# A change to a kernel

A Trainium2 kernel in Tile. Each change is traced through the code before it is run; then its result is given, and at the end why.

## The inputs

From the reference program:

~~~python
D_MODEL = 1024
BATCH = 1
SEQ = 128
DEPTH = 2
DEC_BATCH = 1
DEC_SEQ = 256
PAST_LEN = 128
GRID_W = 64
N_S5_LAYERS = (DEPTH + 1) // 2
N_RET_LAYERS = DEPTH // 2
S5_WIDTH = D_MODEL // 2
CONV_WIDTH = D_MODEL - S5_WIDTH
S5_GROUP_CH = 16
S5_GROUPS = S5_WIDTH // S5_GROUP_CH
S5_STATE = 64
CONV_K = 3
HY_IN = S5_WIDTH + 3 * CONV_WIDTH
HY_MIX = S5_WIDTH + CONV_WIDTH
RET_HEADS = 8
RET_DK = D_MODEL // RET_HEADS
RET_DV = 2 * RET_DK
RET_QK = RET_HEADS * RET_DK
RET_V = RET_HEADS * RET_DV
RET_IN = 2 * RET_QK + 2 * RET_V
RET_CHUNK = 128
ROPE_BASE = 10000.0
MLP_HIDDEN = 4 * D_MODEL
N_MOD = 6
EPS = 1e-6
kernel_name = 'hybrid_s5_conv_retention_diffusion_step'
F32 = jnp.float32
~~~

The reference program's inputs, by name, type and shape:

~~~text
x_prompt: float32 [1, 128, 1024]
x_sample: float32 [1, 256, 1024]
state_s5_re: float32 [1, 1, 2, 32, 64]
state_s5_im: float32 [1, 1, 2, 32, 64]
state_ret: float32 [1, 1, 2, 8, 128, 256]
c: float32 [1, 1024]
c_ctx: float32 [1024]
norm1_w: float32 [2, 1024]
norm2_w: float32 [2, 1024]
ada_w: float32 [2, 1024, 6144]
ada_b: float32 [2, 6144]
hy_in_w: float32 [1, 1024, 2048]
hy_out_w: float32 [1, 1024, 1024]
s5_lam_re: float32 [1, 2, 32, 64]
s5_lam_im: float32 [1, 2, 32, 64]
s5_log_step: float32 [1, 2, 32]
s5_b_re: float32 [1, 2, 32, 64, 16]
s5_b_im: float32 [1, 2, 32, 64, 16]
s5_c_re: float32 [1, 2, 32, 16, 64]
s5_c_im: float32 [1, 2, 32, 16, 64]
s5_d: float32 [1, 512]
s5_glu_w: float32 [1, 512, 512]
s5_glu_b: float32 [1, 512]
conv_w: float32 [1, 3, 512]
conv_b: float32 [1, 512]
ret_in_w: float32 [1, 1024, 6144]
ret_out_w: float32 [1, 2048, 1024]
ret_gamma_logit: float32 [1, 2, 8]
ret_gn_w: float32 [1, 2048]
mlp_w1: float32 [2, 1024, 4096]
mlp_w2: float32 [2, 4096, 1024]
final_norm_w: float32 [1024]
~~~

## The kernel

This version passes the check below. Parts that the changes do not touch are left out, as marked.

~~~python
import math
from contextlib import ExitStack, nullcontext
import numpy as np
import concourse.bass as bass
import concourse.tile as tile
from concourse import mybir
F32 = mybir.dt.float32
F32R = mybir.dt.float32r
I32 = mybir.dt.int32
AF = mybir.ActivationFunctionType
ALU = mybir.AluOpType
MUL, ADD, SUB = ALU.mult, ALU.add, ALU.subtract
D = 1024
T = 384
NH = 8
DK = 128
DV = 256
EPS = 1e-6
RS = -1.0 / 8192
MAGIC = 12582912.0
LN2_HI = 0.693359375
LN2_LO = -2.12194440e-4
TWO_PI = 2.0 * math.pi
# ... lines 24 to 26 left out
STATE = 64
SEG = 32 * STATE
import itertools
STREAMS = (("ada0", 16), ("u", 4), ("conv", 12), ("ada1", 24), ("glu", 2), ("hyo", 8),
           ("mlp0", 64), ("rin", 48), ("rout", 16), ("mlp1", 64))
def sub_ap(t, offset, dims, p0=0, pn=128):
    base = t[p0:p0 + pn]
    ap0 = list(base.ap)[0]
    return bass.AP(tensor=base.tensor, offset=base.offset + offset, ap=[list(ap0)] + dims)
def drain(g):
    while True:
        try:
            next(g)
        except StopIteration as e:
            return e.value
def turns(a, b):
    while True:
        next(b, None)
        try:
            yield next(a)
        except StopIteration as e:
            for _ in b:
                pass
            return e.value
class Trunk:
    def __init__(self, tc, a, o, es, dbg=None):
        self.tc, self.nc, self.a, self.o, self.es, self.dbg = tc, tc.nc, a, o, es, dbg or {}
        pool = lambda **k: es.enter_context(tc.tile_pool(**k))
# ... lines 55 to 57 left out
        self.ps = pool(name="ps", bufs=1, space=bass.MemoryType.PSUM)
        self.at = {}
# ... lines 60 to 66 left out
    def name(self, s):
        self.uid += 1
        return f"{s}_{self.uid}"
    def ct(self, shape, dt=F32, nm="c"):
        n = self.name(nm)
        return self.cst.tile(shape, dt, name=n, tag=n)
    def unit(self, dt=F32, nm="u", tag="t", width=T):
        tag = tag if tag in self.ubufs else "u"
        return self.up.tile([128, T], dt, name=self.name(nm), tag=tag, bufs=self.ubufs[tag])[:, :width]
    def bank(self, tag="mm"):
        return self.ps.tile([128, 512], F32, name=self.name(tag), tag=tag,
                            bufs={"mm": 4, "aux": 3, "ada": 1}[tag])
    def dump(self, nm, ap):
        if nm in self.dbg:
            self.nc.sync.dma_start(self.dbg[nm], ap)
    @staticmethod
    def lat(t):
        return t.rearrange("p (b c) -> p b c", b=3)[:, 0::2, :]
    @staticmethod
    def lat2(t):
        return t.rearrange("p (b c) -> p b c", b=2)
    @property
    def halves(self):
        return (1, self.lat), (0, lambda t: t[:, 128:256])
    def wraw(self, stream, pool=None, nb=3):
        w = (pool or self.wp).tile([128, 1024], F32, name=self.name("w"), tag="w", bufs=nb)
        self.nc.sync.dma_start(w, self.a["wts"][self.at[stream]])
        self.at[stream] += 1
        return w
    def wchunk(self, stream, k, lo="dve", **kw):
        return self.wsplit(self.wraw(stream), k, lo, **kw)
    def wsplit(self, w, k, lo, pin=lambda i: i):
        nc = self.nc
        hi = self.wp.tile([128, 1024], F32R, name=self.name("wh"), tag="wh", bufs=2)
        lw = self.wp.tile([128, 1024], F32R, name=self.name("wl"), tag="wl", bufs=2)
        pin(nc.scalar.activation(hi, w, AF.Copy))
        (nc.gpsimd if lo == "pool" else nc.vector).tensor_sub(lw, w, hi.bitcast(F32))
        r = lambda t: t.rearrange("p (k n) -> p k n", k=k)
        return r(hi), r(lw)
    def whi(self, w):
        hi = self.wp.tile([128, 1024], F32R, name=self.name("wh"), tag="wh", bufs=2)
        self.nc.scalar.activation(hi, w, AF.Copy)
        return hi
    def wlo(self, w, hi, k):
        lw = self.wp.tile([128, 1024], F32R, name=self.name("wl"), tag="wl", bufs=2)
        self.nc.vector.tensor_sub(lw, w, hi.bitcast(F32))
        r = lambda t: t.rearrange("p (k n) -> p k n", k=k)
        return r(hi), r(lw)
    def mm3(self, out, wh, wl, xh, xl, start, stop):
        mm = self.nc.tensor.matmul
        mm(out, wh, xh, start=start, stop=False)
        mm(out, wh, xl, start=False, stop=False)
        mm(out, wl, xh, start=False, stop=stop)
    def split(self, t, lo="dve", tag="h"):
        hi, lw = self.unit(F32R, "hi", tag), self.unit(F32R, "lo", tag)
        self.nc.scalar.activation(hi, t, AF.Copy)
        (self.nc.vector if lo == "dve" else self.nc.gpsimd).tensor_sub(lw, t, hi.bitcast(F32))
        return hi, lw
    def dense_k_outer(self, stream, hs, order, lo="dve"):
        outs = [self.bank() for _ in range(4)]
        self.k_outer_part(stream, outs, hs, order, True, True, lo)
        return outs
    def k_outer_part(self, stream, outs, hs, order, first, last, lo="dve"):
        for _ in self.k_outer_gen(stream, outs, hs, order, first, last, lo):
            pass
    def k_outer_gen(self, stream, outs, hs, order, first, last, lo="dve", width=T):
        for c in range(len(order) // 2):
            wh, wl = self.wchunk(stream, 2, lo)
            for i in range(2):
                kc = order[2 * c + i]
                xh, xl = hs(kc)
                for n in range(4):
                    s = slice(128 * n, 128 * n + 128)
                    self.mm3(outs[n][:, :width], wh[:, i, s], wl[:, i, s], xh, xl,
                             first and c == 0 and i == 0, last and c == len(order) // 2 - 1 and i == 1)
                    yield 0.5
    def dense_tile(self, stream, hs, order, lo="dve", bank="mm", width=T):
        return drain(self.dense_tile_gen(stream, hs, order, lo, None, bank, width))
    def dense_tile_gen(self, stream, hs, order, lo="dve", first=None, bank="mm", width=T):
        out = self.bank(bank)
        n = len(order)
        for c in range(n // 8):
            wh, wl = first or self.wchunk(stream, 8, "pool" if lo == "both" and c % 2 else lo)
            for i in range(8):
                j = 8 * c + i
                xh, xl = hs(order[j])
                self.mm3(out[:, :width], wh[:, i], wl[:, i], xh, xl, j == 0, j == n - 1)
                yield 0.5
        return out
    def fill(self, us):
        self.credit += us
        while self.credit > 0 and self.bg is not None:
            try:
                self.credit -= next(self.bg)
            except StopIteration:
                self.bg = None
    def ada_gen(self, stream, targets, pool, nb, bank="ada"):
        nc = self.nc
        ps = self.bank(bank)
        for c in range(4):
            w = self.wraw(stream, pool, nb).rearrange("p (k j n) -> p k j n", k=2, j=4)
            for k in range(2):
                for j in range(4):
                    nc.tensor.matmul(ps[32 * j:32 * j + 32, :128], self.sct[:, 2 * c + k, :], w[:, k, j],
                                     start=c + k == 0, stop=c + k == 4, tile_position=(0, 32 * j))
            if c == 3:
                ev = self.cst.tile([128, 128], F32, name=self.name("adaev"), tag="adaev", bufs=2)
                nc.scalar.activation(ev, ps[:, :128], AF.Copy)
            yield 0.5
        yield 0.0
        m, fc = targets
        o = self.mod[:, 0, m, fc]
        col = ps[:, 128:256].rearrange("p (j c) -> p j c", j=4)
        b = self.ada_b[:, 0, m, fc]
        shape = [128, 4, 32]
        if len(o.shape) == 4:
            col = col.rearrange("p (m k) c -> p m k c", m=2)
            shape = [128, 2, 2, 32]
        nc.tensor.matmul(col, self.ident, b[..., None].to_broadcast(shape), start=True, stop=False)
        nc.tensor.matmul(ps[:, 128:256], ev, self.ident, start=False, stop=True)
        nc.scalar.copy(o, col[..., :2])
        yield 0.4
    ADA_REST = [(0, 5)] + [(1, m) for m in range(6)]
    def ada_dve(self, n):
        nc = self.nc
        for _ in range(n):
# ... lines 193 to 200 left out
            for cnd in range(2):
                junk = self.ap.tile([128, 1024], F32, name=self.name("junk"), tag="junk", bufs=1)
# ... lines 203 to 208 left out
    def ada_to(self, n):
        while self.ada_next < n:
            self.ada_dve(1)
            for m, l, k, wi in ((24, 1, 1, 2), (48, 1, 4, 3)):
                if self.ada_next == m:
                    self.ada_gain(l, k, wi)
    def ada_gain(self, l, m, wi, fcs=slice(0, 8)):
        nc = self.nc
        s = self.mod[:, l, m, fcs]
        n = s.shape[1]
        nc.vector.scalar_tensor_tensor(s, s, 1.0, self.nw[:, wi, fcs][:, :, None].to_broadcast([128, n, 2]),
                                       op0=ADD, op1=MUL)
# ... lines 221 to 225 left out
        for _ in range(3):
# ... lines 227 to 233 left out
    def rsqrt3(self, v, between=lambda: None):
        st = lambda nm, dt: self.cst.tile([128, 3], dt, name=self.name(nm), tag=nm, bufs=2)
        return self.rsqrt(v, st("rsq_i", I32), st("rsq_t", F32), between)
    def ssq(self, kc, x):
        nc = self.nc
        if kc == 0:
            self.acc = self.xp.tile([128, T], F32, name=self.name("acc"), tag="acc", bufs=1)
            nc.scalar.activation(self.acc, x, AF.Square)
            return
        q = self.xp.tile([128, T], F32, name=self.name("sq"), tag="sq", bufs=2)
        nc.scalar.activation(q, x, AF.Square)
        nc.vector.tensor_add(self.acc, self.acc, q)
    def norm_columns(self, between=lambda: None):
        st = self.square_sums(self.acc)
        between()
        return self.rsqrt3(self.mean(st), between)
    def square_sums(self, q):
        st = self.bank("aux")
        for b in range(3):
            self.nc.tensor.matmul(st[:, b:b + 1], q[:, 128 * b:128 * b + 128], self.ones[:, 0:1],
                                  start=True, stop=True)
        return st[:, :3]
    def mean(self, st):
        v = self.cst.tile([128, 3], F32, name=self.name("rsv"), tag="rsv", bufs=2)
        self.nc.vector.tensor_scalar(v, st, 1.0 / D, EPS, op0=MUL, op1=ADD)
        return v
    def spread(self, y):
        bc = self.bank("aux")
        for b in range(3):
            self.spread_block(y, b, bc)
        return bc[:, :T]
    def spread_block(self, y, b, bc):
        self.nc.tensor.matmul(bc[:, 128 * b:128 * b + 128], y[:, b:b + 1].to_broadcast([128, 128]),
                              self.ident, start=True, stop=True)
    def make_hi(self, kc, x, rs, l, msh, msc, hi):
        nc = self.nc
        sh, sc = self.mod[:, l, msh, kc], self.mod[:, l, msc, kc]
        for c, w in self.halves:
            nc.vector.scalar_tensor_tensor(w(x), w(x), sc[:, c:c + 1], w(rs), op0=MUL, op1=MUL)
            nc.scalar.activation(w(hi), w(x), AF.Identity, bias=sh[:, c:c + 1])
    def make_lo(self, kc, x, l, msh, hi, lw):
        sh = self.mod[:, l, msh, kc]
        for c, w in self.halves:
            self.nc.vector.scalar_tensor_tensor(w(lw), w(x), sh[:, c:c + 1], w(hi).bitcast(F32), op0=ADD, op1=SUB)
    def modulate(self, kc, l, msh, msc, t, pin=lambda i: i):
        sh, sc = self.mod[:, l, msh, kc], self.mod[:, l, msc, kc]
        for c, w in self.halves:
            pin(self.nc.scalar.activation(w(t), w(t), AF.Identity, bias=sh[:, c:c + 1], scale=sc[:, c:c + 1]))
    def hsplit(self, t, act):
        n = t.shape[1]
        nc = self.nc
        hi, lw = (self.hp.tile([128, T + 2], F32R, name=self.name("h"), tag="h", bufs=18)[:, :n] for _ in range(2))
        if act:
            nc.scalar.activation(hi, t, AF.Copy)
        else:
            nc.vector.tensor_copy(hi, t)
        nc.vector.tensor_sub(lw, t, hi.bitcast(F32))
        return hi, lw
    def first_group(self, stream, l, msh, msc):
        nc = self.nc
        xs = []
        for k in range(8):
            t = self.hp.tile([128, T + 2], F32, name=self.name("pre"), tag="pre", bufs=2)
# ... lines 297 to 303 left out
        with self.tc.manual_schedule(engines={mybir.EngineType.PE}):
            for i, _ in enumerate(self.k_outer_gen(stream, outs, lambda k: xs[k], list(range(8)), True, True,
# ... lines 306 to 308 left out
                if i == 15:
                    rs = self.hp.tile([128, T], F32, name=self.name("rs"), tag="rs", bufs=1)
                    nc.scalar.copy(rs, self.spread(cols))
            outs.append(self.dense_tile(stream, lambda k: xs[k], list(range(8)), bank="aux", width=T + 2))
        return outs, rs, xs
    def normed(self, rs, l, msh, msc):
        hs = []
        for k in range(8):
            t = self.unit(nm="t")
            self.nc.vector.tensor_mul(t, self.x[k], rs)
            self.modulate(k, l, msh, msc, t, self.tc.keep_in_program_order)
            hs.append(self.hsplit(t, k % 2))
        return hs
    def apply_norm(self, ps, rs, func):
        nc = self.nc
        b = self.cst.tile([128, 2], F32, name=self.name("nb"), tag="nb", bufs=2)
        nc.scalar.copy(b, ps[:, T:T + 2])
        t = self.unit(nm="t")
        nc.vector.tensor_mul(t, ps[:, :T], rs)
        nc.scalar.activation(self.lat(t), self.lat(t), func, bias=b[:, 1:2])
        nc.scalar.activation(t[:, 128:256], t[:, 128:256], func, bias=b[:, 0:1])
        return t
    def residual(self, kc, ps, l, mg):
# ... lines 332 to 334 left out
        q = self.xp.tile([128, T], F32, name=self.name("sq"), tag="sq", bufs=2) if kc == 7 else None
# ... lines 336 to 342 left out
        else:
            self.ssq(kc, x)
    def exp(self, pool, x, n):
        return drain(self.exp_gen(pool, x, n))
    def exp_gen(self, pool, x, n):
        nc = self.nc
        v = nc.vector
        mk = lambda dt=F32: pool.tile([128, n], dt, name=self.name("ex"), tag="ex_i" if dt == I32 else "ex", bufs=4)
# ... lines 351 to 395 left out
    def load_x(self, alloc):
        xs = []
        for k in range(8):
            xs.append(alloc(k))
            self.nc.sync.dma_start(xs[k], self.a["xt"][k])
        return xs
    def ada_pool(self, es):
        nc = self.nc
        self.ap = p = es.enter_context(self.tc.tile_pool(name="ada", bufs=1))
        self.ada_w = lambda: p.tile([128, 1024], F32, name=self.name("aw"), tag="aw", bufs=2)
        self.scr = self.ap.tile([128, 2, D], F32, name=self.name("scr"), tag="scr")
        for i in range(2):
            nc.sync.dma_start(self.scr[:, i], self.a["condr"][i:i + 1].to_broadcast([128, D]))
        nc.scalar.activation(self.scr, self.scr, AF.Silu)
    def hybrid(self):
        nc, tc, a = self.nc, self.tc, self.a
        v, g = nc.vector, nc.gpsimd
        with ExitStack() as es:
            pool = lambda **k: es.enter_context(tc.tile_pool(**k))
            self.ubufs = {"u": 18}
            self.up = pool(name="uA", bufs=1)
            sp = pool(name="s5", bufs=1)
            st = lambda shape, nm, p=sp: p.tile(shape, F32, name=nm, tag=nm)
            z = self.s5 = {}
            z["U4"] = st([128, 16, 96], "U4")
            z["M"] = st([128, 16, 4, 32], "M")
# ... lines 422 to 425 left out
            z["cpp"] = tc.tile_pool(name="cp", bufs=1, side="right")
            z["CP"] = st([128, 2, 32, 4, 2, 16], "CP", z["cpp"].__enter__())
            z["apc"] = st([128, 2, 4, 4, 2, 4], "apc")
            rp = pool(name="run", bufs=1)
            pp = tc.tile_pool(name="prep", bufs=1)
            z["pp"] = pp.__enter__()
            z["B"] = st([128, 2, 32, 16], "B", z["pp"])
            wdp = tc.tile_pool(name="wd", bufs=1)
            z["wdp"] = wdp.__enter__()
            z["lag"] = st([128, 2, 4, 2, 16], "lag", z["pp"])
            E = mybir.EngineType
            with tc.manual_schedule(engines={E.PE, E.DVE, E.Activation, E.Pool, E.SP}):
# ... lines 438 to 440 left out
                z["sxp"] = tc.tile_pool(name="sx", bufs=1, side="right")
                X = z["X"] = st([128, 97, 2, 2, 16], "X", z["sxp"].__enter__())
                g.tensor_copy(X[:, 0].rearrange("p r d q -> p d r q"), z["H0"])
                g.memset(X[:, 32], 0.0)
                z["app"] = tc.tile_pool(name="ada1", bufs=1, side="right")
                z["ap"] = z["app"].__enter__()
                us = [self.s5_rows(rp, t) for t in range(4)]
                self.s5_chunks(0, us)
                self.s5_chunks(1, us)
                lk, out = self.tr_gen(), self.outputs_gen(rp)
                for t in range(4):
                    for u in range(4):
                        self.s5_in(t, u)
                        self.fill(0.25)
                        if t == 2 and u == 3:
                            nc.scalar.mul(z["C"][:, 1], z["C"][:, 1], -1.0)
                            next(lk)
                        if u == 1 and t < 2:
                            self.s5_chunks(t + 2, us)
                self.s5_tables(0)
            es.enter_context(tc.manual_schedule(engines={E.PE}))
            self.scan_start()
            for k in range(63):
                self.scan_step(k)
                if k < 10:
                    next(lk, None)
                    next(lk, None)
                    self.fill(0.6)
                    if k == 9:
                        for _ in lk:
                            pass
                        pp.__exit__(None, None, None)
                        z["rp2"] = pool(name="run2", bufs=1)
                        z["xt"] = st([128, 4, 2, 2, 4, 96], "XT", pool(name="xt", bufs=1))
                        z["adag"] = self.ada_all()
                else:
                    self.fill(1.0)
                if k % 4 == 0:
                    next(out, None)
                if k == 31:
                    self.scan_final()
                if k in (35, 39, 43, 47):
                    self.s5_order((k - 35) // 4, 0, 64)
            for t in range(4):
                self.s5_order(t, 64, 96)
            self.dump("X", X)
            self.hybrid_rest(hs, rp, es)
    def outputs_gen(self, rp):
        for t in range(4):
            yield from self.s5_outputs(rp, t)
    def first_products(self, z, rp):
        nc, tc, a = self.nc, self.tc, self.a
        v, g = nc.vector, nc.gpsimd
        with tc.tile_pool(name="ada0", bufs=1, side="right") as ap:
            ts = self.load_x(lambda k: self.unit(nm="x"))
            s5 = self.s5_powers()
            step = lambda: next(s5, None)
            flat = [z[n].rearrange(r) for n, r in (("U4", "p a b -> p (a b)"), ("M", "p a b c -> p (a b c)"))]
            sq = lambda i: flat[i % 2][:, T * (i // 2):T * (i // 2) + T]
# ... lines 500 to 504 left out
            uo = [self.bank() for _ in range(4)]
            ada = [self.ada_gen("ada0", (slice(0, 2), slice(2 * p, 2 * p + 2)), ap, 5,
                                ("ada", "aux")[p % 2]) for p in range(4)]
            rs = self.xp.tile([128, T], F32, name="rs0", tag="acc", bufs=1)
            wb = self.bank("aux")
            def warm(n):
                for _ in range(n):
                    nc.tensor.matmul(wb[:, :128], self.ident, self.ident, start=True, stop=True)
            def chunks(p, n):
                for _ in range(n):
                    next(ada[p])
            def shift(p):
                drain(ada[p])
                self.ada_gain(0, 1, 0, slice(2 * p, 2 * p + 2))
            def modulate(p):
                for k in (2 * p, 2 * p + 1):
                    self.modulate(k, 0, 0, 1, ts[k])
                    hs.append((self.unit(F32R), self.unit(F32R)))
                    nc.scalar.activation(hs[k][0], ts[k], AF.Copy)
            def lows(p):
                for k in (2 * p, 2 * p + 1):
                    v.tensor_sub(hs[k][1], ts[k], hs[k][0].bitcast(F32))
            def u(k):
                wh, wl = wu[k // 2]
                for n in range(4):
                    s = slice(128 * n, 128 * n + 128)
                    self.mm3(uo[n][:, :T], wh[:, k % 2, s], wl[:, k % 2, s], hs[k][0], hs[k][1], k == 0, k == 7)
            drain(s5)
            nc.sync.dma_start(z["B"], a["s5b"])
            drain(self.s5_gain())
            self.s5_higher()
            warm(4)
            for k in range(8):
                for b in range(3):
                    nc.tensor.matmul(uo[b][:, :1], sq(k)[:, 128 * b:128 * b + 128], self.ones[:, 0:1],
                                     start=k == 0, stop=k == 7)
            var = self.cst.tile([128, 3], F32, name="rsv0", tag="rsv", bufs=2)
            for b in range(3):
                v.tensor_scalar(var[:, b:b + 1], uo[b][:, :1], 1.0 / D, EPS, op0=MUL, op1=ADD)
            cols = self.rsqrt3(var)
            chunks(0, 4)
            bc = self.spread(cols)
            nc.scalar.copy(rs, bc)
# ... lines 548 to 554 left out
            tr = self.s5_trs(0)
            next(tr)
            modulate(0)
            self.s5_dup(0, 2)
# ... lines 559 to 561 left out
            lows(0)
            next(tr)
            chunks(1, 1)
            wu.append(self.wlo(raw[0], wh, 2))
            raw.append(self.wraw("u"))
            for k in range(2, 8):
                v.tensor_mul(ts[k], ts[k], rs)
            for p in range(4):
                if p:
                    for i in range(4):
                        self.s5_dup(p, i)
                    tr = self.s5_trs(p)
                    next(tr)
                if p < 3:
                    shift(p + 1)
                u(2 * p)
                if p:
                    next(tr)
                if p < 3:
                    modulate(p + 1)
                    wh = self.whi(raw[p + 1])
                    pre = self.s5_pre(p + 1)
                    next(pre)
                else:
                    wh = self.whi(w)
                    self.s5_tables(1)
                u(2 * p + 1)
                next(tr)
                if p < 3:
                    drain(pre)
                    lows(p + 1)
                    wu.append(self.wlo(raw[p + 1], wh, 2))
                else:
                    z["first"] = self.wlo(w, wh, 8)
                if p == 0:
                    nc.sync.dma_start(z["C"], a["s5c"])
                if p < 2:
                    chunks(p + 2, 4)
                    raw.append(self.wraw("u"))
                elif p == 2:
                    w = self.wraw("conv")
                    nc.sync.dma_start(z["H0"], a["s5h0"])
                for _ in tr:
                    pass
            z["uo"] = uo
        return hs
    def tr_gen(self):
        for t in range(4):
            yield from self.s5_lk(t)
    def s5_powers(self):
        nc, z = self.nc, self.s5
        v = nc.vector
        pp = z["pp"]
        z["sm"] = sm = lambda n=32: pp.tile([128, n], F32, name=self.name("sp"), tag=f"sp{n}", bufs=20 if n == 32 else 3)
        lr, li = self.lam_re, self.lam_im
        ls, den, t0 = sm(), sm(), sm()
        v.tensor_copy(ls, self.lstep)
        yield
        def size():
            v.tensor_mul(den, lr, lr)
            yield
            v.tensor_mul(t0, li, li)
            yield
            v.tensor_add(den, den, t0)
            yield
            v.reciprocal(den, den)
            yield
        dt = yield from turns(self.exp_gen(pp, ls, 32), size())
        la, th, k, sn = sm(), sm(64), sm(), sm(64)
        v.tensor_mul(th[:, :32], li, dt)
# ... lines 632 to 634 left out
        def angle():
# ... lines 636 to 648 left out
            yield
        mag = yield from turns(self.exp_gen(pp, la, 32), angle())
        z["pw"] = pw = pp.tile([128, 2, 4, 32], F32, name="pw", tag="pw")
        z["f"] = f = sm(64)
# ... lines 653 to 664 left out
    def s5_higher(self):
        nc, z = self.nc, self.s5
        pw, sm = z["pw"], z["sm"]
        g = nc.vector
        for i, (a, b) in ((2, (1, 0)), (3, (1, 1))):
            (ar, ai), (br, bi) = ((pw[:, 0, n], pw[:, 1, n]) for n in (a, b))
            t1, t2, t3, t4 = (sm() for _ in range(4))
            for o, x, y in ((t1, ar, br), (t2, ai, bi), (t3, ar, bi), (t4, ai, br)):
                g.tensor_mul(o, x, y)
            g.tensor_sub(pw[:, 0, i], t1, t2)
            g.tensor_add(pw[:, 1, i], t3, t4)
    def s5_gain(self):
        nc, z = self.nc, self.s5
        v, g = nc.vector, nc.gpsimd
        B, f = z["B"], z["f"]
        bcj = lambda x, n: x[:, None, :, None].to_broadcast([128, n, 32, 16])
        P1, P2 = (z["pp"].tile([128, 2, 32, 16], F32, name=f"W{i}", tag=f"wsp{i + 2}") for i in (0, 1))
        v.tensor_mul(P2, B, bcj(f[:, 32:], 2))
        v.tensor_mul(P1, B, bcj(f[:, :32], 2))
        yield
        v.tensor_sub(B[:, 0], P1[:, 0], P2[:, 1])
        v.tensor_add(B[:, 1], P1[:, 1], P2[:, 0])
        yield
    def s5_tables(self, i):
        nc, z = self.nc, self.s5
        A = z["A"]
        pv = z["pw"].rearrange("p r k (t d q) -> p r k t d q", t=4, d=2)
        if i == 0:
            for r in range(2):
                nc.scalar.copy(z["apc"][:, r, :, :, 0, :], pv[:, r, :, :, 0, :])
                nc.scalar.copy(z["apc"][:, r, :, :, 1, :], pv[:, r, ::-1, :, 1, :])
            return
        for d in range(2):
            for o in range(2):
                for r in range(2):
                    w = A[:, o, :, r, d].rearrange("p s (t q) -> p s t q", t=4)
                    src = pv[:, o ^ r, 3, :, d, :][:, None].to_broadcast([128, 2, 4, 4])
                    nc.scalar.mul(w, src, -1.0 if r > o else 1.0)
    def s5_pre(self, t):
        nc, z = self.nc, self.s5
        v = nc.vector
        pp, B, pw = z["pp"], z["B"], z["pw"]
        z["W", t] = w = pp.tile([128, 2, 8, 4, 16], F32, name=f"wsp{t}", tag=f"wsp{t}")
        j = slice(8 * t, 8 * t + 8)
        nc.scalar.copy(w[:, :, :, 0], B[:, :, j])
        for r, (op, pairs) in enumerate(((SUB, ((0, 0), (1, 1))), (ADD, ((0, 1), (1, 0))))):
            pr = [pp.tile([128, 8, 3, 16], F32, name=self.name("pq"), tag=f"pq{i}", bufs=2) for i in range(2)]
# ... lines 712 to 717 left out
    def s5_w(self, t, d, r, q):
        w = self.s5["W", t][:, r, 4 * d + q]
        return w if d else w[:, ::-1]
    def s5_dup(self, t, u):
        nc, z = self.nc, self.s5
        d, r = divmod(u, 2)
        z["wd", u] = wd = z["wdp"].tile([128, 4, 4, 2, 16], F32, name=self.name("wd"), tag="wd", bufs=5)
        w = z["W", t][:, r, 4 * d:4 * d + 4]
        if d == 0:
            w = w[:, :, ::-1]
        for g in range(2):
            nc.scalar.mul(wd[:, :, :, g], w, self.half[:, g:g + 1])
    def s5_trs(self, t):
        nc, z = self.nc, self.s5
        for u in range(4):
            ps = self.bank("aux")
            wd = z["wd", u]
            for q in range(4):
# ... lines 736 to 743 left out
    def s5_rows(self, rp, t):
        x = rp.tile([128, T], F32, name=self.name("uc"), tag="t", bufs=4)
        (self.nc.vector.tensor_copy if t % 2 else self.nc.scalar.copy)(
            x.rearrange("p (s c) -> p s c", s=4), self.s5["uo"][t][:, :T].rearrange("p (c s) -> p s c", s=4))
        return x
    def s5_chunks(self, t, us):
        nc, z = self.nc, self.s5
        ps = self.bank("aux")
        for q in range(4):
            for s in range(4):
                nc.tensor.matmul(ps[32 * s:32 * s + 32, 96 * q:96 * q + 96], self.ident[:, 32 * q:32 * q + 32],
                                 us[t][:, 96 * s:96 * s + 96], start=True, stop=True, tile_position=(0, 32 * s))
        (nc.vector.tensor_copy if t % 2 else nc.scalar.copy)(
            z["U4"][:, 4 * t:4 * t + 4].rearrange("p q c -> p (q c)"), ps[:, :T])
    def s5_order(self, t, a, b):
        X, o = self.s5["X"], self.s5["xt"][:, t]
        q = slice(4 * t, 4 * t + 4)
        r = lambda x: x.rearrange("p c r q -> p r q c")
        pin = self.tc.keep_in_program_order
        pin(self.nc.scalar.copy(o[:, :, 0, :, a:b], r(X[:, a:b, :, 0, q])))
        pin((self.nc.vector.tensor_copy if b == 96 else self.nc.scalar.copy)(
            o[:, :, 1, :, 96 - b:96 - a], r(X[:, b - 1:a - 1 if a else None:-1, :, 1, q])))
    def s5_in(self, t, u):
        nc, z = self.nc, self.s5
        d, r = divmod(u, 2)
        ws = z["ws", t, u]
        ps = self.bank("aux")
        for q in range(4):
            nc.tensor.matmul(ps[:, 96 * q:96 * q + 96], ws[:, q], z["U4"][:, 4 * t + q], start=True, stop=True)
# ... lines 773 to 776 left out
        seg = src.rearrange("p q (s c) -> p q s c", s=3)
        q = slice(4 * t, 4 * t + 4)
        X = z["X"][:, :, r, d, q]
        copy(X[:, 1:].rearrange("p (s c) q -> p q s c", s=3)[:, :, :, :31], seg[:, :, :, :31])
        copy(X[:, 64::32].rearrange("p s q -> p q s"), seg[:, :, :2, 31])
    def s5_lk(self, t):
        nc, z = self.nc, self.s5
        pp = z["pp"]
        cb = pp.tile([128, 2, 8, 2, 16], F32, name=self.name("Cb"), tag="Cb", bufs=2)
        for g in range(2):
            nc.scalar.mul(cb[:, :, :, g], z["C"][:, :, 8 * t:8 * t + 8], self.half[:, g:g + 1])
        dg = pp.tile([128, 32], F32, name=self.name("dg"), tag="dg", bufs=2)
        nc.scalar.mul(dg, self.eye4, self.s5_d[:, t:t + 1])
        yield
        ps = self.bank("aux")
        for d in range(2):
            for r in range(2):
# ... lines 794 to 803 left out
        flat = lambda d, s: lag[:, d, s].rearrange("p g c -> p (g c)")
        mp = self.bank("aux")
        for tau in range(4):
            for i in range(3):
# ... lines 808 to 816 left out
    def s5_outputs(self, pool, t):
        nc, z = self.nc, self.s5
        g = nc.gpsimd
        C, CP, apc = z["C"], z["CP"], z["apc"]
        j = slice(8 * t, 8 * t + 8)
        av = lambda r: apc[:, r, :, t].rearrange("p k d q -> p (d q) k")[:, :, :, None].to_broadcast([128, 8, 4, 16])
        cv = lambda r: C[:, r, j][:, :, None, :].to_broadcast([128, 8, 4, 16])
        for r in range(2):
            z1, z2 = (pool.tile([128, 8, 4, 16], F32, name=self.name("Z"), tag=f"Z{i}", bufs=2 - i) for i in range(2))
# ... lines 826 to 831 left out
    def scan_start(self):
        z = self.s5
        b = self.bank("aux")
        z["Ap"], z["p"] = b[:, :256], b[:, 256:]
        self.nc.scalar.copy(z["Ap"], z["A"].rearrange("p o s r d q -> p (o s r d q)"))
    def scan_step(self, k):
        z, v = self.s5, self.nc.vector
        X, A, p = z["X"], z["Ap"], z["p"]
        if k < 32:
# ... lines 841 to 854 left out
    def scan_final(self):
        z = self.s5
        self.nc.scalar.copy(z["fin"], z["X"][:, 96].rearrange("p r d q -> p d r q"))
        self.nc.sync.dma_start(self.o["s5"], z["fin"])
    def conv(self, rp, i, cg, vv, bg):
        nc = self.nc
        g = nc.gpsimd
        cv = rp.tile([128, 388], F32, name=self.name("cv"), tag="cv", bufs=1)
# ... lines 863 to 866 left out
        tp = [rp.tile([128, 386], F32, name=self.name("tp"), tag=f"tp{w}", bufs=1) for w in range(3)]
# ... lines 868 to 876 left out
    def conv_gen(self, hs, rp):
        nc, z = self.nc, self.s5
        h = lambda k: hs[k]
        z["adag"] = None
        self.rb = {"b": 8, "t": 4}
        z["bt"] = bt = []
        unit = lambda dt=F32, tag="t": (rp if tag == "t" else z["rp2"]).tile(
            [128, T], dt, name=self.name("cvb"), tag=tag, bufs=self.rb[tag])
        count = [0.0]
        def ada():
            if z["adag"] is not None:
                count[0] += 1
                if count[0] % 2 == 0:
                    return next(z["adag"], 0.0)
            return 0.0
        for i in range(4):
            parts = []
            for w in range(3):
                n = 3 * i + w
                g = self.dense_tile_gen("conv", h, list(range(8)), "dve" if n == 1 else "pool",
                                        z.pop("first", None))
                ps = None
                while ps is None:
                    try:
                        yield next(g)
                    except StopIteration as e:
                        ps = e.value
                    yield ada()
                u = unit()
                nc.scalar.copy(u, ps[:, :T])
                parts.append(u)
            self.conv(z["rp2"], i, *parts)
            hi, lw = unit(F32R, "b"), unit(F32R, "b")
            nc.scalar.activation(hi, parts[0], AF.Copy)
            nc.gpsimd.tensor_sub(lw, parts[0], hi.bitcast(F32))
            bt.append((hi, lw))
        z["order"] = order = [4, 5, 6, 7, 0, 1, 2, 3]
        z["outs"] = outs = [self.bank() for _ in range(4)]
        for c in self.k_outer_gen("hyo", outs, lambda k: bt[k - 4], order[:4], True, False):
            yield c
            yield ada()
        for c in z["adag"]:
            yield c
    def ada_all(self):
        for m in (2, 3, 4):
            for f in range(0, 8, 4):
                yield from self.ada_gen("ada1", (m, slice(f, f + 4)), self.s5["ap"], 3,
                                        "aux" if f else "ada")
    def hybrid_rest(self, hs, rp, es):
        nc, tc, a, z = self.nc, self.tc, self.a, self.s5
        v, g = nc.vector, nc.gpsimd
        CP, U4, M = z["CP"], z["U4"], z["M"]
        ua, ub = self.up, {"u": 18}
        rb = self.rb
        zs = []
        self.up, self.ubufs = ua, ub
        for t in range(4):
            y = self.bank("aux")
            for tau in range(4):
                for i in range(5):
                    for q in range(4):
                        jp = 4 * t + q
                        if i == 0:
# ... lines 940 to 954 left out
        bt, outs, order = z["bt"], z["outs"], z["order"]
        for _ in z["adag"]:
            pass
        self.ada_gain(0, 4, 1)
        z["app"].__exit__(None, None, None)
        z["sxp"].__exit__(None, None, None)
        z["cpp"].__exit__(None, None, None)
        px = self.es.enter_context(tc.tile_pool(name="x", bufs=1, side="right"))
        self.hp = px
        self.xall = px.tile([128, 8, T], F32, name="x", tag="x")
        self.x = self.load_x(lambda k: self.xall[:, k])
        at = []
        for c in range(2):
            wh, wl = self.wchunk("glu", 4)
            for n in range(2):
                i = 2 * c + n
                ps = self.bank("aux")[:, :T]
                s = slice(128 * n, 128 * n + 128)
                for k in range(4):
                    self.mm3(ps, wh[:, k, s], wl[:, k, s], zs[k][1], zs[k][2], k == 0, k == 3)
# ... lines 975 to 984 left out
        mix = lambda k: at[k] if k < 4 else bt[k - 4]
        self.k_outer_part("hyo", outs, mix, order[4:], False, True, "pool")
        for i in range(4):
            self.residual(i, outs[i][:, :T], 0, 2)
        for i in range(4, 8):
            self.residual(i, self.dense_tile("hyo", mix, order, "pool" if i % 2 else "dve")[:, :T], 0, 2)
        for k in range(8):
            self.dump(f"x1_{k}", self.x[k])
    def mlp(self, l, ada, ada2):
        nc, tc = self.nc, self.tc
        v = nc.vector
        with tc.tile_pool(name=f"mlp{l}", bufs=1) as up:
# ... lines 997 to 1001 left out
            def act(r):
                nc.scalar.activation(r, r, AF.Square)
                hid.append(self.split(r, tag="g"))
                ada()
            for ps in outs:
                act(self.apply_norm(ps, rs, AF.Relu))
            for n in range(27):
                if l == 0 and n == 4:
                    self.lg = self.log_gamma(self.ap)
                act(self.apply_norm(self.dense_tile(f"mlp{l}", h, K8, width=T + 2), rs, AF.Relu))
            self.ada_to(8 if l == 0 else 56)
# ... lines 1013 to 1023 left out
    def log_gamma(self, p):
        v = self.nc.vector
        mk = lambda nm: p.tile([128, 16], F32, name=nm, tag=nm)
# ... lines 1027 to 1040 left out
    def retention(self, ada):
# ... lines 1042 to 1044 left out
        with ExitStack() as es:
            up = es.enter_context(tc.tile_pool(name="ret", bufs=1))
# ... lines 1047 to 1050 left out
            with tc.tile_pool(name="heads", bufs=1) as hp:
                os_, sq_st, ts = self.heads(hp, outs, rs, hs, es, ada)
            ahead = len(ts)
            self.up = es.enter_context(tc.tile_pool(name="mixed", bufs=1))
            n8 = lambda nm, dt=F32: self.up.tile([8, T], dt, name=self.name(nm), tag=nm, bufs=1)
# ... lines 1056 to 1061 left out
            one = self.up.tile([8, 8], F32R, name="one", tag="one")
# ... lines 1063 to 1065 left out
            for i in range(16):
# ... lines 1067 to 1069 left out
                if e == 0:
                    bc = self.bank("aux")
                    row = one[:, hd:hd + 1].to_broadcast([8, 128])
                    nc.tensor.matmul(bc[:, :T], row, rh, start=True, stop=False)
# ... lines 1074 to 1078 left out
                self.dump(f"w{i}", t)
                ada()
            wt = lambda k: ws[k]
            for n in range(2):
# ... lines 1083 to 1087 left out
    def gate(self, hs, step=lambda: None):
        ps = None
        g = self.dense_tile_gen("rin", lambda k: hs[k], list(range(8)))
        while ps is None:
            try:
                next(g)
                step()
            except StopIteration as e:
                ps = e.value
        t = self.unit(nm="sg")
        self.nc.scalar.activation(t, ps[:, :T], AF.Silu)
        return t
    def heads(self, up, outs, rs, hs, es, ada):
# ... lines 1101 to 1104 left out
        rot = up.tile([128, 512], F32, name="rot", tag="v", bufs=2).rearrange("p (i c) -> p i c", i=2)
        nc.sync.dma_start(rot, a["rot"])
        dst = up.tile([128, 6, 128], F32, name="dst", tag="dst")
        nc.sync.dma_start(dst, a["dist"])
        qd = up.tile([128, 2, 256], F32, name="qd", tag="qd")
        nc.sync.dma_start(qd, a["qdist"])
        kd = up.tile([128, 2, 8], F32, name="kd", tag="kd")
# ... lines 1112 to 1115 left out
        def rotary(ps, scale):
            r = self.unit(nm="qk", tag="u")
            w = up.tile([128, 384], F32, name=self.name("sw"), tag="dm", bufs=2)[:, :256]
            for b in range(4):
                src = ps[32 * (b ^ 1):32 * (b ^ 1) + 32, :T]
                nc.scalar.activation(self.lat2(w[32 * b:32 * b + 32]), self.lat(src), AF.Copy, scale=scale)
            nc.scalar.activation(r[:, 128:256], ps[:, 128:256], AF.Copy, scale=scale)
            v.scalar_tensor_tensor(self.lat(r), self.lat(ps[:, :T]), scale, self.lat2(rot[:, 0]),
                                   op0=MUL, op1=MUL)
            v.tensor_mul(w, w, rot[:, 1])
            v.tensor_add(self.lat(r), self.lat(r), self.lat2(w))
            return r
        qs, ks = [], []
        for ps in outs:
            qs.append(rotary(self.apply_norm(ps, rs, AF.Identity), DK ** -0.5))
        for i in range(3):
            qs.append(rotary(self.dense_tile("rin", h, K8), DK ** -0.5))
            ada()
        for _ in range(8):
            ks.append(rotary(self.dense_tile("rin", h, K8), 1.0))
            ada()
        es.enter_context(tc.manual_schedule(engines={mybir.EngineType.PE}))
        sq_st = self.bank("ada")
        sel = up.tile([128, 64], F32R, name="sel", tag="sel")
        z = self.unit(nm="z", width=64)
# ... lines 1141 to 1144 left out
        def step():
            if heads:
                try:
                    next(heads[0])
                    heads.append(heads.pop(0))
                except StopIteration:
                    heads.pop(0)
        for grp in range(4):
            pv = [self.bank() for _ in range(3)]
            for c in range(4):
                wh, wl = self.wchunk("rin", 2)
                for b in range(3):
                    s = slice(128 * b, 128 * b + 128)
                    for i in range(2):
                        k = 2 * c + i
# ... lines 1160 to 1163 left out
            for b in range(3):
                if b == 1:
                    vt.append(up.tile([128, 512], F32, name=self.name("v"), tag="v", bufs=2))
                    nc.scalar.copy(vt[1], pv[1])
                    continue
                vt.append([up.tile([128, 512], F32R, name=self.name("v2"), tag="v2", bufs=8) for _ in range(2)])
# ... lines 1170 to 1173 left out
            for hd in (2 * grp, 2 * grp + 1):
                s = slice(256 * (hd % 2), 256 * (hd % 2) + 256)
                heads.append(self.attend(up, hd, qs[hd], ks[hd], vt, s, lg, kd, dst, qd, sq_st, sel))
        ts = [self.gate(hs, step) for _ in range(5)]
# ... lines 1178 to 1180 left out
    def attend(self, up, hd, q, k, vt, vs, lg, kd, dst, qd, sq_st, sel):
# ... lines 1182 to 1185 left out
        tl = lambda n, nm, bufs=2, dt=F32: up.tile([128, n], dt, name=self.name(nm), tag=nm, bufs=bufs)
        lat, lat2 = self.lat, self.lat2
        def halve(x, nm):
            n = 512 if nm == "s0" else 256
            hi, lo = tl(n, nm + "h", dt=F32R), tl(n, nm + "l", dt=F32R)
            view = lat2 if len(x.shape) == 3 else lambda t: t
            nc.scalar.activation(view(hi), x, AF.Copy)
            (v if nm in ("q0", "q1") else g).tensor_sub(view(lo), x, view(hi).bitcast(F32))
            return hi, lo
# ... lines 1195 to 1213 left out
        yield
        sc, ob = self.bank("aux"), [self.bank("aux")]
        for J in range(2):
            s = slice(128 * J, 128 * J + 128)
            self.mm3(sc[:, 256 * J:256 * J + 256], kh[:, s], kl[:, s], qh, ql, True, True)
        mm(ob[0][:, T:], k[:, 128:256], q[:, 128:256], start=True, stop=True)
# ... lines 1220 to 1233 left out
        for _ in range(3):
            yield
        acc = self.unit(nm="oq", tag="t")
        for e, o in enumerate((q, k)):
            s = slice(vs.start + 128 * e, vs.start + 128 * e + 128)
            if e:
                ob.append(self.bank("aux"))
            ps = ob[e]
            for d in range(2):
                t = slice(256 * d + 128 * e, 256 * d + 128 * e + 128)
                self.mm3(lat(ps[:, :T]), s0[0][:, t], s0[1][:, t], *qf[d], d == 0, False)
            for J in range(2):
# ... lines 1246 to 1266 left out
        for _ in range(2):
# ... lines 1268 to 1271 left out
    def run(self):
# ... lines 1273 to 1275 left out
        self.ada_pool(self.es)
        def ada(first, last, calls):
            n = [0]
            def f():
                n[0] += 1
                self.ada_to(min(last, first + (last - first) * n[0] // calls))
            return f
# ... lines 1283 to 1300 left out
    def last_residual(self, kc, ps, l, mg):
        nc = self.nc
        g, x = self.mod[:, l, mg, kc], self.x[kc]
        q = self.xp.tile([128, T], F32, name=self.name("sq"), tag="sq", bufs=2)
        v = self.mean(self.square_sums(self.acc))
        for c, w in reversed(self.halves):
            nc.vector.scalar_tensor_tensor(w(x), w(ps), g[:, c:c + 1], w(x), op0=MUL, op1=ADD)
            nc.scalar.activation(w(q), w(x), AF.Square)
        nc.vector.scalar_tensor_tensor(v, self.square_sums(q), 1.0 / D, v, op0=MUL, op1=ADD)
        self.last_sums = v
def body(tc, a, o, dbg=None):
    with ExitStack() as es:
        Trunk(tc, a, o, es, dbg).run()
# ... lines 1314 to 1334 left out
def layouts(i):
# ... lines 1336 to 1350 left out
    def k_outer(st, w, cols, order):
        w = kn(w)[:, :, cols]
        for p in range(len(order) // 2):
            streams[st].append(np.stack([w[order[2 * p]], w[order[2 * p + 1]]], 1).reshape(128, 1024))
    def tiles(st, w, n, order):
        w = kn(w)[:, :, 128 * n:128 * n + 128]
        for p in range(len(order) // 8):
            streams[st].append(w[order[8 * p:8 * p + 8]].transpose(1, 0, 2).reshape(128, 1024))
    K8 = list(range(8))
    ada = i["ada_w"]
    hin = i["hy_in_w"][0]
    def ada_cols(ks, w):
        w = kn(w)
        for p in range(4):
            ks.append(w[2 * p:2 * p + 2].transpose(1, 0, 2).reshape(128, 1024))
# ... lines 1366 to 1420 left out
    def states(v):
        v = v.reshape((2, 4, 4, 2, 64) + v.shape[3:])
        return v.transpose((3, 4, 1, 0, 2) + tuple(range(5, v.ndim))).reshape((128, 32) + v.shape[5:])
# ... lines 1424 to 1427 left out
    small[:, 290:322] = np.tile(np.eye(32, dtype=f), (4, 1))
# ... lines 1429 to 1438 left out
_OUTS = {"yt": (8, 128, T), "s5": (128, 2, 2, 16), "ret": (2, NH, 128, DV)}
def kernel(**inputs):
# ... lines 1441 to 1444 left out
    a = {k: nc.dram_tensor(k, v.shape, mybir.dt.from_np(v.dtype), kind="ExternalInput").ap()
         for k, v in arrays.items()}
    o = {k: nc.dram_tensor(k, s, F32, kind="ExternalOutput").ap() for k, s in _OUTS.items()}
# ... lines 1448 to 1453 left out
    s5 = np.asarray(r["s5"]).reshape(2, 64, 2, 2, 16).transpose(3, 2, 4, 0, 1).reshape(2, 1, 1, 2, 32, 64)
# ... lines 1455 to 1458 left out
~~~

## The check

Each version is built for the chip and then run in the instruction-level simulator with its race detector on. The run must end, and the outputs must be finite and agree with the reference within bounds. A version can fail by a data race, a semaphore race, a deadlock, NaN or inf, wrong values, a read of memory that it has not written, or a refusal by the build. The simulator fills memory that was never written with NaN and refuses most reads of bytes that still belong to an earlier tile. Tile gives a tile its slot at its first write; tiles of one tag take their slots in the order in which the code first writes them, while other ready work may be reordered; a deadlock over slots is found when the kernel is built. The race detector takes semaphore waits and drains, with what follows from them, as order. Queue order serves between TensorE's matmuls and transposes, except in the row-tile case below; on another engine it does not order a compute instruction's write after an earlier compute instruction's read, whatever the distance. It also counts as data races, when nothing orders them, two engines on one PSUM bank and 32-partition quadrant, reads included; two matmuls from different row tiles of one tiling mode into one bank and quadrant; and two Pool instructions in which different Q7 cores both read or both write the same 16 partitions, the cores being counted from each operand's start partition. A wait on an engine's compute instruction covers its earlier compute instructions. Most reads of SBUF or PSUM bytes last written under another tensor's name are refused, padding included.

## Change 1, to the kernel above

~~~diff
--- before.py
+++ after.py
@@ -472,7 +472,7 @@
                         pp.__exit__(None, None, None)
                         z["rp2"] = pool(name="run2", bufs=1)
                         z["xt"] = st([128, 4, 2, 2, 4, 96], "XT", pool(name="xt", bufs=1))
-                        z["adag"] = self.ada_all()
+                        z["adag"] = self.ada_all(z["ap"], 6 - self.ada1, 3, ("ada", "aux"))
                 else:
                     self.fill(1.0)
                 if k % 4 == 0:
@@ -529,6 +529,9 @@
                 for n in range(4):
                     s = slice(128 * n, 128 * n + 128)
                     self.mm3(uo[n][:, :T], wh[:, k % 2, s], wl[:, k % 2, s], hs[k][0], hs[k][1], k == 0, k == 7)
+            self.ada1 = 0
+            early = self.ada_all(ap, 3, 5, ("ada", "ada"))
+            more = lambda: next(early, None)
             drain(s5)
             nc.sync.dma_start(z["B"], a["s5b"])
             drain(self.s5_gain())
@@ -577,6 +580,7 @@
                 u(2 * p)
                 if p:
                     next(tr)
+                    more()
                 if p < 3:
                     modulate(p + 1)
                     wh = self.whi(raw[p + 1])
@@ -587,6 +591,8 @@
                     self.s5_tables(1)
                 u(2 * p + 1)
                 next(tr)
+                if p:
+                    more()
                 if p < 3:
                     drain(pre)
                     lows(p + 1)
@@ -602,7 +608,11 @@
                     w = self.wraw("conv")
                     nc.sync.dma_start(z["H0"], a["s5h0"])
                 for _ in tr:
-                    pass
+                    if p:
+                        more()
+                more()
+            for _ in early:
+                pass
             z["uo"] = uo
         return hs
     def tr_gen(self):
@@ -917,11 +927,11 @@
             yield ada()
         for c in z["adag"]:
             yield c
-    def ada_all(self):
-        for m in (2, 3, 4):
-            for f in range(0, 8, 4):
-                yield from self.ada_gen("ada1", (m, slice(f, f + 4)), self.s5["ap"], 3,
-                                        "aux" if f else "ada")
+    def ada_all(self, pool, n, nb, banks):
+        for i in range(self.ada1, self.ada1 + n):
+            self.ada1 += 1
+            m, f = 2 + i // 2, 4 * (i % 2)
+            yield from self.ada_gen("ada1", (m, slice(f, f + 4)), pool, nb, banks[i % 2])
     def hybrid_rest(self, hs, rp, es):
         nc, tc, a, z = self.nc, self.tc, self.a, self.s5
         v, g = nc.vector, nc.gpsimd
~~~

### Trace

1. The diff, hunk by hunk.
   - Hunk 1: the later generator becomes `self.ada_all(z["ap"], 6 - self.ada1, 3, ("ada", "aux"))`. It touches stream `ada1`, tag `w` with 3 slots in pool `ada1`, and PSUM tags `ada` and `aux`.
   - Hunk 2: `self.ada1 = 0`, then `early = self.ada_all(ap, 3, 5, ("ada", "ada"))` and `more` are set in `first_products`. It touches pool `ada0`, tag `w` with 5 slots, and PSUM tag `ada` only.
   - Hunks 3 and 4: `more()` after a `next(tr)`, twice, when `p` is nonzero.
   - Hunk 5: `more()` inside `for _ in tr:` when `p` is nonzero, one unconditional `more()` at the end of each trip, then a drain of `early`.
   - Hunk 6: `ada_all` takes a pool, a count, a slot count and banks, and advances `self.ada1`.

2. Index arithmetic of hunk 6. The old loops gave (m, f) = (2,0), (2,4), (3,0), (3,4), (4,0), (4,4). The new `m, f = 2 + i // 2, 4 * (i % 2)` gives the same six for i = 0..5. `range(self.ada1, self.ada1 + n)` is evaluated once, before the increments, so the early call covers 0, 1, 2. Afterwards `self.ada1` is 3, and the later call gets n = 3 and covers 3, 4, 5. Generator bodies start at the first `next`; the argument `6 - self.ada1` is evaluated after `first_products` has drained `early`. Six groups of four chunks are 24, which matches `("ada1", 24)`. Closed.

3. Weight slots. `self.wraw(stream, pool, nb)` uses tag `w` in `ap` with nb = 5 in both streams, so no shape or slot count changes: [128, 1024] F32. Stream counters are separate (`self.at["ada0"]`, `self.at["ada1"]`). Chunk tiles are read only by the eight matmuls emitted right after their DMA, so no chunk tile has a late reader. `early` is drained inside the `with tc.tile_pool(name="ada0", ...)`, since `for _ in early:` has the indent of `z["uo"] = uo`. Closed.

4. Operands of the moved group. `self.sct` and `self.ident` are already used by `ada_gen("ada0", ...)` in the same function. `self.mod[:, 0, m, fc]` for m = 2, 3, 4 is written by `nc.scalar.copy(o, col[..., :2])`, as before only earlier. The printed reader, `self.ada_gain(0, 4, 1)`, comes in `hybrid_rest`, after both generators are drained. `ev` is tag `adaev` with two buffers; it is written when c == 3 and read by that group's last matmul. Legal for the engines, since the same instructions are used.

5. The PSUM bank of tag `ada`. `bufs={"mm": 4, "aux": 3, "ada": 1}`: one slot. Its users in `first_products` before the change are `("ada", "aux")[p % 2]`, so `ada[0]` and `ada[2]`; `ada[1]` and `ada[3]` use `aux`. Now `early` is a third user. Question: is `ada[2]`'s tile finished before `early` first writes its own?

6. Run by hand, p = 0.
   - `shift(1)` drains `ada[1]`, on `aux`.
   - Further on, `if p < 2: chunks(p + 2, 4)` runs four `next(ada[2])`. The first calls `ps = self.bank("ada")`; chunks c = 0..3 issue 8 matmuls each into `ps[32 * j:32 * j + 32, :128]`. At c == 3 `ev` is copied out, and the generator stops at the fourth `yield 0.5`. What remains of `ada[2]` is the `yield 0.0`, `nc.tensor.matmul(col, self.ident, ...)` and `nc.tensor.matmul(ps[:, 128:256], ev, ...)`, both into the same tile, and the scalar copy out of it.
   - `for _ in tr:` runs with p = 0, so no `more()` inside it.
   - The unconditional `more()` runs. It starts `early`: i = 0, `ada_gen("ada1", (2, slice(0, 4)), ap, 5, "ada")`, `ps = self.bank("ada")`, one weight DMA, 8 matmuls into the new `ada` tile, then a yield.

7. p = 1. `shift(2)` runs `drain(ada[2])`, which issues the two matmuls into the OLD `ada` tile and the scalar copy from it. So the code's TensorE order is: `ada[2]` chunks, `early` chunk 0, and only then `ada[2]`'s last two matmuls.

8. Could the slot be handed over before `ada[2]` ends? A tile's release depends on all its accessors, the `shift(2)` matmuls and copy among them. `early` chunk 0's first matmul is the new tile's first write, so it needs the one slot and must wait for that release.

9. Could the scheduler move `ada[2]`'s matmuls ahead of `early` chunk 0? `first_products` uses `z["wdp"]`, which is opened just before `with tc.manual_schedule(engines={E.PE, E.DVE, E.Activation, E.Pool, E.SP})`, and `z["uo"]` is needed by the printed `self.s5_rows(rp, t)` inside that block. The call itself sits in left-out lines, but those bounds place it in lines 438 to 440, inside the block. There TensorE keeps the order of the code. The chain closes: `early` chunk 0 waits for the release; the release waits for the `shift(2)` matmuls; those stand behind `early` chunk 0 on TensorE. Nothing else frees the slot, as the tag has one buffer. This is a cycle on every schedule.

10. Does an `ada[0]` leftover matter? Its drain stands among left-out lines before `modulate(0)`, and `ada[2]`'s start at the end of p = 0 is unchanged, so no.

11. The remaining places. From p = 1 on, after `shift(2)`, `early` would be the sole user of `ada`: `ada[3]` is on `aux`. The three early groups follow one another inside one generator, each ending with its copy before the next `self.bank("ada")`, so they would hand the slot on in order. The later generator has i = 3 on `aux`, 4 on `ada`, 5 on `aux`, also sequential. The column-tile matmuls of one group write four separate quadrants from one row tile, so no row-tile conflict is seen.

12. Weighing. The index, weight and operand changes close. The `more()` at the end of trip p = 0 claims the one-slot bank while `ada[2]` has only run its chunks, and it precedes `drain(ada[2])` in TensorE's fixed order. The fault lies in slot assignment, met during the build before any simulated value exists. Forecast: a slot deadlock.

Verdict before the run: it deadlocks (chance of passing: 4 in 100).

### Result

The version deadlocked.

~~~text
DeadlockException: Deadlock detected!
Tile ada_101_572 (needed by I-575, InstMatmult from kernel.py::170) is waiting for a slot of tag 'ada' of pool 'ps' (bufs=1); all of that tag's slots are held by ada_93_521.
Tile w_125_710 (needed by I-711, InstDMACopy from kernel.py::93) is waiting for a slot of tag 'w' of pool 'ada0' (bufs=5); all of that tag's slots are held by w_102_573, w_109_623, w_118_670, w_123_690, w_124_700.
If the tiles on a line above must be live at the same time, raise bufs= for their tag or give some of them another tag.
  line 1458, in kernel: with tile.TileContext(nc, schedule_with_timeline_sim=True) as tc:
~~~

## Trying a fix

Steps 6 to 9 found it: `ada_101_572` is `early`'s first bank and `ada_93_521` is `ada[2]`'s, undrained until `shift(2)`. The `w` line follows: `w_102_573` waits for the blocked matmul I-575. The unguarded `more()` must not run at p = 0.

~~~diff
--- before.py
+++ after.py
@@ -611,5 +611,6 @@
                     if p:
                         more()
-                more()
+                if p:
+                    more()
             for _ in early:
                 pass
~~~

`early` now first runs at p = 1, after `shift(2)` has drained `ada[2]`, and `ada[3]` stays on `aux`. Weight chunks are again read by matmuls right after their DMA, so the five slots drain in order. At most two `adaev` tiles live at once, which fits two buffers. The remaining risk is a fault hidden behind the deadlock, in left-out lines or in the later generator's swapped banks; that looks small. Chance of passing: 88 in 100.

The patched version passed the check.

The pass confirms the repair: `early` now opens its bank only after `shift(2)` has drained `ada[2]`. The patched version was not run on a chip. The patch cures the slot cycle and gives up only the one resume of `early` at the end of the trip p = 0. The later generator's banks are not swapped, as the forecast had it: its groups 3, 4 and 5 take `aux`, `ada` and `aux`, as before the change. The group whose bank changed is the early group 1, which moved from `aux` to `ada`. No other place to mend shows.

## Why change 1 failed

A tile's first write waits until a slot of its tag is free, and a slot is freed only after the last access to its holder; the slot wait comes from the message, the fixed TensorE order from `manual_schedule` in the code. Before the change, `ada[2]` was the last user of tag `ada` in `first_products`, so nothing asked for that slot between its chunks and its drain.

On a chip. The build stops while the instructions are being ordered, so no program exists and nothing reaches a chip.

The trace in hindsight. The forecast of a slot deadlock was right. Steps 6 and 7 decided it, and both hold.

Step 9 rested on left-out lines for the place where `first_products` is called; the deadlock bears out that TensorE order was fixed there. Step 3 closed the `w` slots on their own terms; the message's second line likely appears because the bank stall keeps five of them unread. Step 11's view that later hand-overs of `ada` are in order is supported by the patched version, which passed.

To carry over. When a generator that claims a one-slot PSUM tag is interleaved with another under a fixed TensorE order, check at each resume that opens a new tile of that tag that the previous holder's last access has already been issued, not merely its main chunks.
